# A change to a kernel

A Trainium2 kernel in Tile. Each change is traced through the code before it is run; then its result is given, and at the end why.

## The inputs

From the reference program:

~~~python
D_MODEL = 1024
BATCH = 1
SEQ = 256
DEPTH = 2
HEAD_DIM = 64
ROPE_THETA = 10000.0
LN_EPS = 1e-5
A_HEADS = 8
IDX_HEADS = 8
IDX_DIM = 32
DSA_TOPK = 256
DSA_Q_BLOCK = 128
B_HEADS = 8
MOBA_BLOCK = 256
MOBA_TOPK = 3
MOBA_Q_CHUNK = 32
C_HEADS = 16
DILATED_CFG = ((128, 1), (512, 4), (2048, 16))
BAND_BLOCK = 128
D_FF = 2816
N_EXPERTS = 8
TOP_K = 2
D_FF_EXPERT = 3584
MOE_BLOCK = 256
DEEPNORM_ALPHA = (2 * DEPTH) ** 0.25
DEEPNORM_BETA = (8 * DEPTH) ** -0.25
N_EVEN = (DEPTH + 1) // 2
N_ODD = DEPTH // 2
EVEN_SPLITS = (A_HEADS * HEAD_DIM, HEAD_DIM, HEAD_DIM, IDX_HEADS * IDX_DIM, IDX_DIM, IDX_HEADS,
               B_HEADS * HEAD_DIM, B_HEADS * HEAD_DIM, B_HEADS * HEAD_DIM)
EVEN_IN = sum(EVEN_SPLITS)
EVEN_MIX = (A_HEADS + B_HEADS) * HEAD_DIM
ODD_MIX = C_HEADS * HEAD_DIM
ODD_IN = 3 * ODD_MIX
kernel_name = 'hybrid_dsa_moba_dilated_deepnorm_moe'
F32 = jnp.float32
_drawn_inputs = setup_inputs
def setup_inputs(seed: int = 0) -> dict:
    key = jax.random.key(seed)
    ks = jax.random.split(key, 20)
    def nrm(k, shape, scale):
        return jax.random.normal(k, shape, F32) * scale
    beta = DEEPNORM_BETA
    hd = HEAD_DIM
    even_col = jnp.concatenate([
        jnp.ones((A_HEADS * hd + hd,), F32), jnp.full((hd,), beta, F32),
        jnp.ones((IDX_HEADS * IDX_DIM + IDX_DIM + IDX_HEADS + 2 * B_HEADS * hd,), F32),
        jnp.full((B_HEADS * hd,), beta, F32)])
    odd_col = jnp.concatenate([jnp.ones((2 * ODD_MIX,), F32), jnp.full((ODD_MIX,), beta, F32)])
    d = D_MODEL
    return {
        'x': nrm(ks[0], (BATCH, SEQ, d), 1.0),
        'even_w_in': nrm(ks[1], (N_EVEN, d, EVEN_IN), d ** -0.5) * even_col,
        'even_w_out': nrm(ks[2], (N_EVEN, EVEN_MIX, d), EVEN_MIX ** -0.5 * beta),
        'even_ln1_g': 1.0 + nrm(ks[3], (N_EVEN, d), 0.02),
        'even_ln1_b': nrm(ks[4], (N_EVEN, d), 0.02),
        'even_w1': nrm(ks[5], (N_EVEN, d, D_FF), d ** -0.5),
        'even_w3': nrm(ks[6], (N_EVEN, d, D_FF), d ** -0.5),
        'even_w2': nrm(ks[7], (N_EVEN, D_FF, d), D_FF ** -0.5 * beta),
        'even_ln2_g': 1.0 + nrm(ks[8], (N_EVEN, d), 0.02),
        'even_ln2_b': nrm(ks[9], (N_EVEN, d), 0.02),
        'odd_w_in': nrm(ks[10], (N_ODD, d, ODD_IN), d ** -0.5) * odd_col,
        'odd_w_out': nrm(ks[11], (N_ODD, ODD_MIX, d), ODD_MIX ** -0.5 * beta),
        'odd_ln1_g': 1.0 + nrm(ks[12], (N_ODD, d), 0.02),
        'odd_ln1_b': nrm(ks[13], (N_ODD, d), 0.02),
        'odd_router': nrm(ks[14], (N_ODD, d, N_EXPERTS), d ** -0.5),
        'odd_w1': nrm(ks[15], (N_ODD, N_EXPERTS, d, D_FF_EXPERT), d ** -0.5),
        'odd_w3': nrm(ks[16], (N_ODD, N_EXPERTS, d, D_FF_EXPERT), d ** -0.5),
        'odd_w2': nrm(ks[17], (N_ODD, N_EXPERTS, D_FF_EXPERT, d), D_FF_EXPERT ** -0.5 * beta),
        'odd_ln2_g': 1.0 + nrm(ks[18], (N_ODD, d), 0.02),
        'odd_ln2_b': nrm(ks[19], (N_ODD, d), 0.02),
    }
def setup_inputs(seed=0):
    import zlib
    import numpy as np
    out = dict(_drawn_inputs(seed))
    spreads = {}
    factors = {}
    for name, (base, spread) in spreads.items():
        noise = np.random.default_rng([zlib.crc32(name.encode()), seed]).standard_normal(out[name].shape)
        drawn = base * np.exp(spread * noise) if base else spread * noise
        out[name] = __import__('jax').numpy.asarray(drawn.astype(out[name].dtype))
    for name, factor in factors.items():
        out[name] = (out[name] * factor).astype(out[name].dtype)
    return out
~~~

## The kernel

This version passes the check below. Parts that the changes do not touch are left out, as marked.

~~~python
from contextlib import ExitStack, nullcontext
import concourse.bass as bass
import concourse.tile as tile
from concourse import mybir
from concourse._compat import with_exitstack
F32 = mybir.dt.float32
F32R = mybir.dt.float32r
BF16 = mybir.dt.bfloat16
U32 = mybir.dt.uint32
I32 = mybir.dt.int32
AF = mybir.ActivationFunctionType
ALU = mybir.AluOpType
AX = mybir.AxisListType.X
PSUM = bass.MemoryType.PSUM
P = 128
D = 1024
T = 256
KT = D // P
HD = 64
NEG = -1e30
LN_EPS = 1e-5
DEPTH = 2
ALPHA = (2 * DEPTH) ** 0.25
D_FF = 2816
N_EXP = 8
D_FFE = 3584
DSA_K = 64
Q_A, K_A, V_A, I_Q, I_K, I_W, Q_B, K_B, V_B, E_IN = 0, 512, 576, 640, 896, 928, 936, 1448, 1960, 2472
C_ID, C_ZERO, C_TRI, C_D0, C_D1 = 0, 128, 256, 384, 512
C_C64, C_S64, C_C32, C_S32 = 768, 896, 1024, 1088
C_IOTA, C_PW, C_I8, C_UP, C_N = 1152, 1280, 1288, 1296, 1424
def constants():
    import numpy as np
    c = np.zeros((P, C_N), np.float32)
    p = np.arange(P)
    c[:, C_ID:C_ID + P] = np.eye(P)
    i, j = np.arange(T)[:, None], np.arange(T)[None, :]
    causal = j <= i
    neg = np.float32(NEG)
    c[:, C_TRI:C_TRI + P] = np.where(causal, np.float32(0), neg)[:P, :P]
    n = (causal & (i - j <= 128)).astype(np.int64)
    n += causal & ((i - j) % 4 == 0)
    n += causal & ((i - j) % 16 == 0)
    m = np.where(n > 0, np.float32(HD ** 0.5) * np.log(np.maximum(n, 1)).astype(np.float32), neg).astype(np.float32)
    c[:, C_D0:C_D0 + P] = m[:P, :P]
    c[:, C_D1:C_D1 + T] = m[P:, :]
    for dim, cc, cs in ((64, C_C64, C_S64), (32, C_C32, C_S32)):
        inv = np.float32(10000.0) ** (-np.arange(0, dim, 2, dtype=np.float32) / np.float32(dim))
        ang = np.arange(T, dtype=np.float32)[:, None] * inv[None, :]
        co, si = np.cos(ang), np.sin(ang)
        for h in range(2):
            s = slice(h * P, h * P + P)
            c[:, cc + h * dim:cc + (h + 1) * dim] = np.concatenate([co[s], co[s]], 1)
            c[:, cs + h * dim:cs + (h + 1) * dim] = np.concatenate([-si[s], si[s]], 1)
    c[:, C_IOTA:C_IOTA + P] = np.arange(1, P + 1)
    c[:, C_UP:C_UP + P] = (p[:, None] < p[None, :])
    c[:, C_PW] = -0.5
    c[:, C_PW + 1] = LN_EPS
    c[:, C_I8:C_I8 + 8] = np.arange(8)
    return c
def cols(n, m=4):
    return [(c, min(512, n - c), m) for c in range(0, n, 512)]
GRIDS = {
# ... lines 64 to 68 left out
ROWS = {n: {"even_w2": D_FF, "odd_w2": D_FFE}.get(n, D) for n in GRIDS}
def tiled(name, w):
    import numpy as np
    out = []
    for one in w:
        for c, n, m in GRIDS[name]:
            out.append(one[:, c:c + n].reshape(-1, m, P, n).transpose(0, 2, 1, 3).reshape(-1))
    return np.concatenate(out)
class Tiles:
    def __init__(self, name, ap, rows, base=0):
        self.grid, self.ap, self.rows, self.base = GRIDS[name], ap, rows, base
    def __getitem__(self, e):
        t = object.__new__(Tiles)
        t.grid, t.ap, t.rows = self.grid, self.ap, self.rows
        t.base = self.base + e * self.rows * sum(n for _, n, _ in self.grid)
        return t
    def at(self, r0, nr, c0, ncol):
        off = self.base
        for c, n, m in self.grid:
            if c <= c0 < c + n:
                break
            off += self.rows * n
        off += (r0 // m) * P * m * n + (r0 % m) * n + c0 - c
        if ncol == n:
            ap = [[m * n, P], [1, nr * n]]
        else:
            ap = [[m * n, P], [n, nr], [1, ncol]]
        return bass.AP(tensor=self.ap.tensor, offset=self.ap.offset + off, ap=ap)
@with_exitstack
def trunk(ctx: ExitStack, tc: tile.TileContext, a, out, R=6, WB=5, NF=16):
    nc = tc.nc
    V, A, G, TE = nc.vector, nc.scalar, nc.gpsimd, nc.tensor
    W = {n: Tiles(n, a[n], rows) for n, rows in ROWS.items()}
    cp = ctx.enter_context(tc.tile_pool(name="cp", bufs=1))
    rawp = ctx.enter_context(tc.tile_pool(name="rawp", bufs=1))
    wp = ctx.enter_context(tc.tile_pool(name="wp", bufs=WB))
    xp = ctx.enter_context(tc.tile_pool(name="xp", bufs=1))
    gbp = ctx.enter_context(tc.tile_pool(name="gbp", bufs=2))
    fp = ctx.enter_context(tc.tile_pool(name="fp", bufs=1))
    sm = ctx.enter_context(tc.tile_pool(name="sm", bufs=4))
    acc_p = ctx.enter_context(tc.tile_pool(name="acc_p", bufs=4, space=PSUM))
    wk_p = ctx.enter_context(tc.tile_pool(name="wk_p", bufs=4, space=PSUM))
    uid, late = [0], []
    def nm(s):
        uid[0] += 1
        return f"{s}_{uid[0]}"
    def bank(pool, tag):
        return pool.tile([P, 512], F32, tag=tag, name=nm(tag))
    fa = lambda s: fp.tile([P, 512], F32, tag="f", name=nm(s), bufs=NF)
    fb = lambda s: fp.tile([P, 512], F32R, tag="f", name=nm(s), bufs=NF)
    def big(s, dt=F32):
        return rawp.tile([P, 2048], dt, tag=s, name=nm(s), bufs=1).rearrange("p (k t) -> p k t", k=KT)
    acc = lambda: bank(acc_p, "acc")
    wk = lambda: bank(wk_p, "wk")
    cst = cp.tile([P, C_UP], F32, name="cst")
    x0 = xp.tile([P, 2, D], F32, tag="x", name="x0", bufs=2)
    upb = cp.tile([P, 2 * P], BF16, name="upb")
    V.memset(upb, 1.0)
    nc.sync.dma_start(cst[:, :P], a["const"][:, :P])
    def load_x(h):
        nc.sync.dma_start(x0[:, h, :], a["x"][0, h * P:(h + 1) * P, :])
    def warm(ps, n):
        for _ in range(n):
            TE.matmul(ps[:, :2 * P], lhsT=upb[:, P:], rhs=upb, start=True, stop=True)
    load_x(0)
    ident = cst[:, C_ID:C_ID + P]
    def raw():
        slot = "raw"
        if late:
            slot = late.pop(0)
            if slot == "x":
                return xp.tile([P, 2 * D], F32, tag="x", name=nm("raw"), bufs=2)
            late.append(slot)
        return rawp.tile([P, 2048], F32, tag=slot, name=nm("raw"), bufs=R if slot == "raw" else 1)
    def load(w, r0, nr, c0, ncol):
        t = raw()
        v = t[:, :nr * ncol].rearrange("p (k f) -> p k f", k=nr)
        src = w.at(r0, nr, c0, ncol)
        nc.sync.dma_start(v if len(src.shape) == 3 else t[:, :nr * ncol], src)
        return v
    def parts(v, hi, lo, by):
        A.activation(hi, v, AF.Copy)
        by.tensor_sub(lo, v, hi.bitcast(F32))
        return hi, lo
    def split(v, by=V):
        _, k, n = v.shape
        t = [wp.tile([P, 1024], F32R, tag=q, name=nm(q)) for q in ("hi", "lo")]
        return parts(v, *(q[:, :k * n].rearrange("p (k f) -> p k f", k=k) for q in t), by)
    def mm3(o, sh, sl, wh, wl, first, last):
        TE.matmul(o, lhsT=sh, rhs=wh, start=first, stop=False)
        TE.matmul(o, lhsT=sh, rhs=wl, start=False, stop=False)
        TE.matmul(o, lhsT=sl, rhs=wh, start=False, stop=last)
    def pieces(w, c0, ncol, n, m=4):
        for r in range(0, KT, m):
            v = load(w, r, m, c0, ncol)
            for q in range(0, m, n):
                yield (r + q, *split(v[:, q:q + n, :]))
    def ahead(w, c0, ncol, r=0):
        v = load(w, r, 4, c0, ncol)
        if r == 0:
            return [(q, *parts(v[:, q:q + 1, :], *(fb(x).rearrange("p (k f) -> p k f", k=1)[:, :, :ncol] for x in ("hi", "lo")), G))
                    for q in range(4)]
        return [(r + q, *split(v[:, q:q + 2, :], G)) for q in (0, 2)]
    def products(o, s, k, wh, wl, late=False):
        n = wh.shape[2]
        if late:
            for j in range(wh.shape[1]):
                for q in range(2):
                    TE.matmul(o[:, :n], lhsT=s(k + j)[q], rhs=wh[:, j, :], start=k + j + q == 0, stop=False)
            for j in range(wh.shape[1]):
                TE.matmul(o[:, :n], lhsT=s(k + j)[0], rhs=wl[:, j, :], start=False, stop=k + j == KT - 1)
            return
        for j in range(wh.shape[1]):
            sh, sl = s(k + j)
            mm3(o[:, :n], sh, sl, wh[:, j, :], wl[:, j, :], k + j == 0, k + j == KT - 1)
    def up(outs, w, c0, ncol, sta, ws=None, between=None):
        if ws is None:
            for q in pieces(w, c0, ncol, 2):
                for o, s in zip(outs, sta):
                    products(o, s, *q)
                yield
        else:
            for i in range(len(sta)):
                for q in ws:
                    products(outs[i], sta[i], *q)
                if i == 0 and between:
                    between()
    def run(*gens):
        for g in gens:
            yield from g
    def step(g, n=1):
        for _ in range(n):
            next(g, None)
    def end(g):
        for _ in g:
            pass
    def bcast(w, q=nc.gpsimd):
        t = gbp.tile([P, D], F32, tag="gb", name=nm("gb"))
        q.dma_start(t, bass.AP(tensor=w.tensor, offset=w.offset, ap=[[0, P], [1, D]]))
        return t
    def to_T(x, h, th, tl):
        for g in range(0, KT, 4):
            ps = wk()
            for j in range(4):
                TE.transpose(ps[:, j * P:(j + 1) * P], x[:, (g + j) * P:(g + j + 1) * P], ident)
            pv = ps.rearrange("p (k t) -> p k t", k=4)
            oh = th[h][:, g:g + 4, :]
            A.activation(oh, pv, AF.Copy)
            V.tensor_sub(tl[h][:, g:g + 4, :], pv, oh.bitcast(F32))
    def layer_norm(xin, f, gt, bt, xo):
        st = sm.tile([P, 2, 6], F32, tag="st", name=nm("st"), bufs=2)
        z = [xo[:, d * 512:d * 512 + 512] for d in range(2)]
        for d in range(2):
            V.scalar_tensor_tensor(z[d], xin[:, d * 512:d * 512 + 512], ALPHA, f[d], op0=ALU.mult, op1=ALU.add)
            V.bn_stats(st[:, d, :], z[d])
        return norm(z, st, gt, bt, xo)
    def norm(z, st, gt, bt, xo):
        mv = sm.tile([P, 2], F32, tag="mv", name=nm("mv"))
        V.bn_aggr(mv, st.rearrange("p a b -> p (a b)"))
        ve = sm.tile([P, 1], F32, tag="ve", name=nm("ve"))
        V.tensor_scalar(ve, mv[:, 1:2], LN_EPS, None, op0=ALU.add)
        rs = sm.tile([P, 1], F32, tag="rs", name=nm("rs"))
# ... lines 231 to 237 left out
        return i.ins, pw.ins
    def rope(dst, ps, h, nh, dim, cc, cs):
        hf = dim // 2
        co = cst[:, cc + h * dim:cc + (h + 1) * dim].unsqueeze(1).broadcast_to([P, nh, dim])
        s0 = cst[:, cs + h * dim:cs + h * dim + hf].unsqueeze(1).broadcast_to([P, nh, hf])
        s1 = cst[:, cs + h * dim + hf:cs + (h + 1) * dim].unsqueeze(1).broadcast_to([P, nh, hf])
        t = fa("rt")[:, :nh * dim].rearrange("p (n d) -> p n d", n=nh)
        V.tensor_mul(t[:, :, :hf], ps[:, :, hf:], s0)
        V.tensor_mul(t[:, :, hf:], ps[:, :, :hf], s1)
        V.tensor_mul(dst, ps, co)
        V.tensor_add(dst, dst, t)
    def blocks_T(src, nb, dst, b0, h):
        ps = wk()
        for j in range(nb):
            TE.transpose(ps[:, j * P:(j + 1) * P], src[:, j * P:(j + 1) * P], ident)
        A.activation(dst[:, b0:b0 + nb, h * P:(h + 1) * P],
                     ps[:, :nb * P].rearrange("p (k t) -> p k t", k=nb), AF.Copy)
    def heads(hs, oh, ol, more=0):
        def scores(two):
            ss = [wk(), wk()]
            for f, t, n in ((0, P, P), (P, T, T)):
                for s, (pair, e, qT, kT, vs, m0, m1) in zip(ss, two):
                    r = slice(e * HD, (e + 1) * HD)
                    TE.matmul(s[:, f:f + n], lhsT=qT[r, f:t], rhs=kT[r, :n], start=True, stop=True)
            return ss
        def probs(hd, s):
            pair, e, qT, kT, vs, m0, m1 = hd
            sb = fa("sb")[:, :P + T]
            mx = sm.tile([P, 2], F32, tag="mx", name=nm("mx"))
# ... lines 267 to 271 left out
            su = sm.tile([P, 2], F32, tag="su", name=nm("su"))
            A.activation(sb[:, :P], sb[:, :P], AF.Exp, bias=mx[:, 0:1], scale=-1.0, accum_out=su[:, 0:1])
            A.activation(sb[:, P:], sb[:, P:], AF.Exp, bias=mx[:, 1:2], scale=-1.0, accum_out=su[:, 1:2])
            rc = sm.tile([P, 2], F32, tag="rc", name=nm("rc"))
# ... lines 276 to 279 left out
        def turned(e, s, sb):
            for j in range(3):
                TE.transpose(s[:, j * P:(j + 1) * P], sb[:, j * P:(j + 1) * P], ident)
            pb = fa("pb")[:, :P + T]
            (A.copy if e == 0 else V.tensor_copy)(pb, s[:, :P + T])
            return pb
        def values(two, ss, pbs):
            pair = two[0][0]
            for h, js in ((1, (0, 1)), (0, (0,))):
                for j in js:
                    for e, (hd, pb) in enumerate(zip(two, pbs)):
                        TE.matmul(ss[h][e * HD:(e + 1) * HD, 3 * P:], lhsT=hd[4][j], rhs=pb[:, (h + j) * P:(h + j + 1) * P],
                                  start=j == 0, stop=j == js[-1])
                o, c = ss[h][:, 3 * P:], slice(h * P, (h + 1) * P)
                A.activation(oh[:, pair, c], o, AF.Copy)
                V.tensor_sub(ol[:, pair, c], o, oh[:, pair, c].bitcast(F32))
        pairs = [hs[i:i + 2] for i in range(0, len(hs), 2)]
        begun = []
        def begin():
            if pairs:
                two = pairs.pop(0)
                ss = scores(two)
                begun.append((two, ss, [probs(hd, s) for hd, s in zip(two, ss)]))
        for _ in range(1 + more):
            begin()
        while begun:
# ... lines 306 to 316 left out
            else:
                yield
    def out_proj(w, oh, ol, accs, groups):
        n = 0
        for g in groups:
# ... lines 322 to 334 left out
    def new_xT():
        return [[xp.tile([P, KT, P], F32R, tag=f"xT{q}{h}", name=nm("xT")) for h in range(2)] for q in range(2)]
    def halves(th, tl):
        return [lambda k, h=h: (th[h][:, k, :], tl[h][:, k, :]) for h in range(2)]
    w_in = W["even_w_in"][0]
    xTh, xTl = new_xT()
    sta = halves(xTh, xTl)
    ps = [acc(), acc()]
# ... lines 343 to 364 left out
    iw = sm.tile([P, 2, 8], F32, tag="iw", name="iw", bufs=1)
# ... lines 366 to 382 left out
    rt = cp.tile([P, KT, N_EXP], F32, name="rt")
    up_f = fa("up")[:, :P]
    nc.sync.dma_start(up_f, a["const"][:, C_UP:])
    V.tensor_copy(upb[:, :P], up_f)
    def proj_heads(w, c0, dst, b0, ws=None, between=None):
        ps = [acc(), acc()]
        yield from up(ps, w, c0, 512, sta, ws, between)
        for h in range(2):
            q = fa("qr").rearrange("p (n d) -> p n d", n=8)
            rope(q, ps[h].rearrange("p (n d) -> p n d", n=8), h, 8, HD, C_C64, C_S64)
            blocks_T(q.rearrange("p n d -> p (n d)"), 4, dst, b0, h)
    def proj_v(w, c0, dst, o0):
        ps = [acc(), acc()]
        yield from up(ps, w, c0, 512, sta)
        for h in range(2):
            A.activation(dst[:, h, o0:o0 + 512], ps[h], AF.Copy)
    tri0 = cst[:, C_TRI:C_TRI + P]
    def index(h):
# ... lines 401 to 417 left out
        for i in range(DSA_K // 8):
            m8 = sm.tile([P, 8], F32, tag="m8", name=nm("m8"))
# ... lines 420 to 425 left out
    def weave(main, filler, n=1):
        for _ in main:
            step(filler, n)
    def weave2(main, filler, limit):
        n = 0
        for i, _ in enumerate(main):
            if i % 3 == 2 and n < limit:
                step(filler)
                n += 1
# ... lines 435 to 437 left out
    def head_list(pairs, qT, kT, vv, m0, m1):
        return [(i, e, qT[:, i, :], kT[:, i, :], [vv[:, h, i * P + e * HD:i * P + (e + 1) * HD] for h in range(2)],
                 m0, m1) for i in pairs for e in range(2)]
# ... lines 441 to 451 left out
    w1, w3, w2 = W["even_w1"][0], W["even_w3"][0], W["even_w2"][0]
# ... lines 453 to 459 left out
    accs = [[acc(), acc()] for h in range(2)]
    op = out_proj(W["even_w_out"][0], oh, ol, accs, [(4, 5), (6, 7), (0, 1, 2, 3)])
    ws = ahead(w1, *chunks[0])
# ... lines 463 to 465 left out
    def finish_ln(accs, xin, gt, bt):
        xo = xp.tile([P, 2, D], F32, tag="x", name=nm("x"), bufs=2)
        th, tl = new_xT()
        layer_norm(xin[:, 0, :], accs[0], gt, bt, xo[:, 0, :])
        to_T(xo[:, 0, :], 0, th, tl)
        i = layer_norm(xin[:, 1, :], accs[1], gt, bt, xo[:, 1, :])
        return xo, halves(th, tl), lambda: to_T(xo[:, 1, :], 1, th, tl), i
    x1, sta, rest, (behind, _) = finish_ln(accs, x0, g1, b1)
    def swiglu(items, ws, between=None, behind=None, next_ws=None, tail=False):
        def gate_T(it, g):
            n = it[4]
            gs = []
            for q in g:
                pt = wk()
                for j in range(n // P):
                    TE.transpose(pt[:, j * P:(j + 1) * P], q[:, j * P:(j + 1) * P], ident)
                gh, gl = fb("gh"), fb("gl")
                A.activation(gh[:, :n], pt[:, :n], AF.Copy)
                V.tensor_sub(gl[:, :n], pt[:, :n], gh[:, :n].bitcast(F32))
                gs.append((gh, gl))
            return gs
        def down(it, gs, fill=iter(())):
            w1, w3, w2, c0, n, sta, accs, first, last, pre, post = it
            nr = n // P
            accs = accs()
            for r in range(0, nr, 2) if not last else [0]:
                ws = []
                m = 1 if tail and it is items[-1] else 2
                for q in range(r, nr if last else r + 2, m):
                    v = load(w2, c0 // P + q, m, 0, D)
                    ws += [split(v[:, j:j + 1, :]) for j in range(m)]
                for i, (gh, gl) in enumerate(gs):
                    for d in range(2):
                        for j, (wh, wl) in enumerate(ws):
                            s = slice((r + j) * P, (r + j + 1) * P)
                            c = slice(d * 512, (d + 1) * 512)
                            mm3(accs[i][d], gh[:, s], gl[:, s], wh[:, 0, c], wl[:, 0, c],
                                first and r + j == 0, last and r + j == nr - 1)
                            step(fill)
            end(fill)
            if post:
                post()
        prev = after = None
        for it in items:
# ... lines 510 to 513 left out
            if fill:
# ... lines 515 to 518 left out
                else:
                    end(fill)
            sta = sta()
            p1 = [wk() for _ in sta]
            u = up(p1, w1, c0, n, sta, ws, between)
            step(u, 2)
            if prev:
                gs = gate_T(*prev)
            end(u)
            s = [fa("sl") for _ in sta]
# ... lines 529 to 531 left out
            if prev and not held:
                down(prev[0], gs)
            p3 = [wk() for _ in sta]
            with tc.issue_after(behind) if ws else nullcontext():
                end(up(p3, w3, c0, n, sta))
            ws = None
            if held:
                down(prev[0], gs)
            for q, p in zip(s, p3):
                V.tensor_mul(q[:, :n], q[:, :n], p[:, :n])
# ... lines 542 to 545 left out
    accs = [[acc(), acc()] for h in range(2)]
    odd_in = W["odd_w_in"][0]
    ws = swiglu([(w1, w3, w2, c0, n, lambda: sta, lambda: accs, i == 0, i == len(chunks) - 1, None, None)
            for i, (c0, n) in enumerate(chunks)], ws, rest, behind, lambda r=0: ahead(odd_in, 0, 512, r))
    x2, sta, rest, (behind, _) = finish_ln(accs, x1, g2, b2)
# ... lines 551 to 556 left out
    ol = big("ol", F32R)
    def proj(g, ws=None, between=None):
        return run(proj_heads(w_in, g * 512, qT, 4 * g, ws, between), proj_heads(w_in, D + g * 512, kT, 4 * g),
                   proj_v(w_in, 2 * D + g * 512, vv, g * 512))
# ... lines 561 to 563 left out
    p1 = proj(1)
    weave(dil(range(4), 0), p1)
    end(p1)
    accs = [[acc(), acc()] for h in range(2)]
    op = out_proj(W["odd_w_out"][0], oh, ol, accs, [(0, 1), (2, 3), (4, 5, 6, 7)])
    w1, w3, w2 = (W[q] for q in ("odd_w1", "odd_w3", "odd_w2"))
    ws = ahead(w1[0], 0, 512)
# ... lines 571 to 574 left out
    x3 = xp.tile([P, 2, D], F32, tag="x", name="x3", bufs=2)
# ... lines 576 to 578 left out
    mask, slot, top = [], [], []
    pw2 = wk()
    io8 = cst[:, C_I8:C_I8 + 8]
    xh, xl = ([t.rearrange("p k t -> p (k t)") for t in q] for q in new_xT())
    for h in range(2):
# ... lines 584 to 595 left out
        with tc.issue_after(behind):
            ls = sm.tile([P, 8], F32, tag="ls", name=nm("ls"), bufs=2)
            V.tensor_copy(ls, lg[:, :8])
            m8 = sm.tile([P, 8], F32, tag="m8", name=nm("m8"))
            i8 = sm.tile([P, 8], U32, tag="i8", name=nm("i8"), bufs=2)
            V.max(m8, ls)
            V.max_index(i8, m8, ls)
            fi = sm.tile([P, 8], F32, tag="fi", name=nm("fi"), bufs=2)
            V.tensor_copy(fi, i8)
            mb = [cp.tile([P, 8], BF16, name=nm("mb")) for _ in range(2)]
# ... lines 606 to 612 left out
    for h in range(2):
        pc = acc()
# ... lines 615 to 620 left out
        mk = sm.tile([P, 8], F32, tag="mk", name=nm("mk"), bufs=2)
        V.tensor_add(mk, mask[h][0], mask[h][1])
        s = cp.tile([P, 8], F32, name=nm("slot"))
        behind = V.scalar_tensor_tensor(s, pc[:, :8], 1.0, mk, op0=ALU.add, op1=ALU.mult).ins
        slot.append(s)
    pc = acc()
    mms = [m for q in mask for m in q]
    for i, m in enumerate(mms):
        TE.matmul(pc[:, :8], lhsT=upb[:, P:], rhs=m, start=i == 0, stop=i == len(mms) - 1)
    count = cp.tile([P, 8], F32, name="count")
    most = cp.tile([1, 1], I32, name="most")
    mx = sm.tile([1, 1], F32, tag="gs", name="mx")
    gg = []
    with tc.issue_after(behind):
        V.tensor_copy(count, pc[:, :8])
        V.tensor_reduce(mx, count[0:1, :], axis=AX, op=ALU.max)
        V.tensor_copy(most, mx)
        for h in range(2):
            m8 = top[h]
            d = sm.tile([P, 4], F32, tag="d", name=nm("d"), bufs=2)
            V.tensor_sub(d[:, 0:1], m8[:, 1:2], m8[:, 0:1])
            A.activation(d[:, 1:2], d[:, 0:1], AF.Exp)
            V.tensor_scalar(d[:, 2:3], d[:, 1:2], 1.0, None, op0=ALU.add)
            V.reciprocal(d[:, 3:4], d[:, 2:3])
            V.tensor_mul(d[:, 2:3], d[:, 1:2], d[:, 3:4])
            gt = cp.tile([P, 8], F32, name=nm("gt"))
            V.tensor_scalar(gt, mask[h][0], d[:, 3:4], None, op0=ALU.mult)
            V.scalar_tensor_tensor(gt, mask[h][1], d[:, 2:3], gt, op0=ALU.mult, op1=ALU.add)
            t = cp.tile([P, 8, 2], F32R, name=nm("gg"))
            A.activation(t[:, :, 0], gt, AF.Copy)
            V.tensor_sub(t[:, :, 1], gt, t[:, :, 0].bitcast(F32))
            gg.append(t)
    zacc = [[acc(), acc()] for h in range(2)]
    def residual():
        identr = fb("identr")[:, :P]
        A.activation(identr, ident, AF.Copy)
        for h in range(2):
            for d in range(2):
                v = x3[:, h, d * 512:(d + 1) * 512]
                hi, lo = fb("xa"), fb("xb")
                A.activation(hi, v, AF.Copy, scale=ALPHA)
                V.scalar_tensor_tensor(lo, v, ALPHA, hi.bitcast(F32), op0=ALU.mult, op1=ALU.subtract)
                TE.matmul(zacc[h][d], lhsT=identr, rhs=hi, start=True, stop=False)
                TE.matmul(zacc[h][d], lhsT=identr, rhs=lo, start=False, stop=False)
    iota = cst[:, C_IOTA:C_IOTA + P]
    state = {}
    new_y = lambda: xp.tile([P, 2, D], F32R, tag="x", name=nm("y"), bufs=2)
    def overflow():
        ws = [raw() for _ in range(2)]
        fs = [fa("more") for _ in range(4)] + [fb("more") for _ in range(2)]
        ys, m = new_y(), fs[3]
        with tc.If(nc.values_load(most, min_val=0, max_val=T) > P):
            over, nth, n = [m[:, 8 * i:8 * i + 8] for i in range(3)]
            V.tensor_scalar(over, count, P + 0.5, None, op0=ALU.is_gt)
            V.tensor_copy(n[:, 0:1], over[:, 0:1])
            for i in range(1, N_EXP):
                V.tensor_add(n[:, i:i + 1], n[:, i - 1:i], over[:, i:i + 1])
            V.tensor_mul(nth, n, over)
            for r in range(3):
                more(r, nth, m[:, 32:64], *ws, *fs, ys)
    def more(r, nth, m, wa, xg, wd0, wd1, g, _, fo, fg, ys):
        wd = wd0, wd1
        g = g[:, :P]
        one, t, col = [m[:, 8 * i:8 * i + 8] for i in range(3)]
        V.tensor_scalar(one, nth, float(r + 1), None, op0=ALU.is_equal)
        def pick(dst, src):
            V.tensor_mul(t, src, one)
            V.tensor_reduce(dst, t, axis=AX, op=ALU.add)
        ei = sm.tile([1, 1], I32, tag="ei", name=nm("ei"), bufs=1)
        pick(col[:, 2:3], io8)
        V.tensor_copy(ei, col[0:1, 2:3])
        e = nc.values_load(ei, min_val=0, max_val=N_EXP - 1)
        oneh = fo[:, :T].rearrange("p (h s) -> p h s", h=2)
        gate = [fg[:, 2 * h:2 * h + 2] for h in range(2)]
        for h in range(2):
            pick(col[:, h:h + 1], slot[h])
            V.tensor_scalar(col[:, h:h + 1], col[:, h:h + 1], float(-P), None, op0=ALU.add)
            V.tensor_scalar(oneh[:, h, :], iota, col[:, h:h + 1], None, op0=ALU.is_equal)
            for i in range(2):
                pick(col[:, 3 + i:4 + i], gg[h][:, :, i].bitcast(F32))
            V.tensor_copy(gate[h], col[:, 3:5])
        for k in range(KT):
            ps = wk()
            for i, xs in enumerate((xh[0], xh[1], xl[0], xl[1])):
                TE.matmul(ps[:, :P], lhsT=xs[:, k * P:(k + 1) * P], rhs=oneh[:, i % 2, :], start=i == 0, stop=i == 3)
            V.tensor_copy(xg[:, k * P:(k + 1) * P], ps[:, :P])
        y = xg[:, D:]
        V.memset(y, 0.0)
        v1, v3 = (a[q].rearrange("e (c r p k f) -> e c r p k f", c=D_FFE // 512, r=2, p=P, k=4)
                  for q in ("odd_w1", "odd_w3"))
        v2 = a["odd_w2"].rearrange("e (c r p k d) -> e c r p k d", c=D_FFE // 512, r=2, p=P, k=2)
        with tc.For_i(0, D_FFE // 512, 1) as c:
            for q in range(4):
                more_block(e, c, q, v1, v3, v2, wa, wd, xg, y, g)
        add_up([y[:, :512], y[:, 512:]], *by_slot(oneh, gate, fo[:, T:]), ys)
    def more_block(e, c, q, v1, v3, v2, wa, wd, xg, y, g):
            for j, w in enumerate((v1, v3)):
                for r in range(2):
                    nc.gpsimd.dma_start(
                        wa[:, j * D + r * 512:j * D + (r + 1) * 512].rearrange("p (k f) -> p k f", k=4),
                        w[bass.ds(e, 1), bass.ds(c, 1), r, :, :, q * P:(q + 1) * P].rearrange("e c p k f -> p (e c k) f"))
            for d in range(2):
                nc.gpsimd.dma_start(wd[d], v2[bass.ds(e, 1), bass.ds(c, 1), q // 2, :, q % 2, d * 512:d * 512 + 512].rearrange(
                    "e c p d -> p (e c d)"))
            ps = wk()
            for j in range(2):
                for k in range(KT):
                    TE.matmul(ps[:, j * P:(j + 1) * P], lhsT=wa[:, j * D + k * P:j * D + (k + 1) * P],
                              rhs=xg[:, k * P:(k + 1) * P], start=k == 0, stop=k == KT - 1)
            A.activation(g, ps[:, :P], AF.Silu)
            V.tensor_mul(g, g, ps[:, P:T])
            for d in range(2):
                c = slice(d * 512, (d + 1) * 512)
                ps = wk()
                TE.matmul(ps, lhsT=g, rhs=wd[d], start=True, stop=True)
                V.tensor_add(y[:, c], y[:, c], ps)
    def gather(e):
        oneh = fb("oneh").rearrange("p (h j s) -> p h j s", h=2, j=2)
        for h in range(2):
            for j in range(2):
                V.tensor_scalar(oneh[:, h, j, :], iota, slot[h][:, e + j:e + j + 1], None, op0=ALU.is_equal)
        xg = []
        for k in range(KT):
            ps = wk()
            for i, xs in enumerate((xh, xl)):
                for h in range(2):
                    TE.matmul(ps[:, i * T:(i + 1) * T], lhsT=xs[h][:, k * P:(k + 1) * P],
                              rhs=oneh[:, h].rearrange("p j s -> p (j s)"), start=h == 0, stop=h == 1)
            t = fb("xg")
            yield
            (A.copy if k % 2 else V.tensor_copy)(t, ps)
            xg.append(t.rearrange("p (a s) -> p a s", a=2))
        state["xg"], state["oneh"] = xg, oneh
    def begin(e):
        if e % 2 == 0:
            yield from gather(e)
        j = e % 2
        ssl = slice(j * P, (j + 1) * P)
        xg, oneh = state["xg"], state["oneh"]
        state["sta", e] = [lambda k: (xg[k][:, 0, ssl], xg[k][:, 1, ssl])]
        state["ot", e] = by_slot(oneh[:, :, j, :], [g[:, e, :] for g in gg], fb("ot")[:, :T])
    def by_slot(oneh, gate, ot):
        gs = sm.tile([P, 1], F32, tag="gs", name=nm("gs"))
        ps = wk()
        for h in range(2):
            TE.transpose(ps[:, h * P:(h + 1) * P], oneh[:, h, :].bitcast(F32), ident)
        for h in range(2):
            TE.matmul(ps[:, T:T + 2], lhsT=oneh[:, h, :], rhs=gate[h], start=h == 0, stop=h == 1)
        A.activation(ot, ps[:, :T], AF.Copy)
        V.tensor_copy(gs, ps[:, T:T + 1])
        V.tensor_add(gs, gs, ps[:, T + 1:T + 2])
        return ot, gs
    def e_acc(e):
        if ("acc", e) not in state:
            state["acc", e] = [[wk(), wk()]]
        return state["acc", e]
    def add_up(ys, ot, gs, y, last=False):
        for d in range(2):
            c = slice(d * 512, (d + 1) * 512)
            p = ys[d]
            yh, yl = y[:, 0, c], y[:, 1, c]
            A.activation(yh, p, AF.Copy, scale=gs)
            V.scalar_tensor_tensor(yl, p, gs, yh.bitcast(F32), op0=ALU.mult, op1=ALU.subtract)
            for h in range(2):
                s = slice(h * P, (h + 1) * P)
                TE.matmul(zacc[h][d], lhsT=ot[:, s], rhs=yh, start=False, stop=False)
                TE.matmul(zacc[h][d], lhsT=ot[:, s], rhs=yl, start=False, stop=last)
    def combine(e):
        add_up(state["acc", e][0], *state["ot", e], new_y(), e == N_EXP - 1)
    items = []
    for e in range(N_EXP):
        ch = [(c, 512) for c in range(0, D_FFE, 512)]
        if e == N_EXP - 1:
            ch[-1:] = [(D_FFE - 512, 256), (D_FFE - 256, 256)]
        for i, (c, n) in enumerate(ch):
            first, last = i == 0, i == len(ch) - 1
            pre = (lambda e=e: begin(e) if e % 2 == 0 else end(begin(e))) if first else residual if e == 0 and i == 2 else overflow if (e, i) == (5, 1) else None
            items.append((w1[e], w3[e], w2[e], c, n, lambda e=e: state["sta", e], lambda e=e: e_acc(e), first, last,
                          pre, (lambda e=e: combine(e)) if last else None))
    swiglu(items, ws, behind=behind, tail=True)
    xo = xp.tile([P, 2, D], F32, tag="x", name="xo", bufs=2)
    stats = []
    for h in range(2):
        st, mv, ve, rs, nm_ = [sm.tile([P, n], F32, tag=q, name=nm(q), bufs=b)
# ... lines 805 to 825 left out
_INS = ["x", "even_w_in", "even_w_out", "even_ln1_g", "even_ln1_b", "even_w1", "even_w3", "even_w2", "even_ln2_g",
        "even_ln2_b", "odd_w_in", "odd_w_out", "odd_ln1_g", "odd_ln1_b", "odd_router", "odd_w1", "odd_w3", "odd_w2",
        "odd_ln2_g", "odd_ln2_b"]
def kernel(**inputs):
# ... lines 830 to 834 left out
    for name in _INS:
# ... lines 836 to 840 left out
        args[name] = nc.dram_tensor(f"in_{name}", v.shape, mybir.dt.from_np(v.dtype), kind="ExternalInput").ap()
    arrays["in_const"] = constants()
    args["const"] = nc.dram_tensor("in_const", (P, C_N), F32, kind="ExternalInput").ap()
    out = nc.dram_tensor("out_0", (1, T, D), F32, kind="ExternalOutput").ap()
# ... lines 845 to 849 left out
~~~

## The check

Each version is built for the chip and then run in the instruction-level simulator with its race detector on. The run must end, and the outputs must be finite and agree with the reference within bounds. A version can fail by a data race, a semaphore race, a deadlock, NaN or inf, wrong values, a read of memory that it has not written, or a refusal by the build. The simulator fills memory that was never written with NaN and refuses most reads of bytes that still belong to an earlier tile. Tile gives a tile its slot at its first write; tiles of one tag take their slots in the order in which the code first writes them, while other ready work may be reordered; a deadlock over slots is found when the kernel is built. The race detector takes semaphore waits and drains, with what follows from them, as order. Queue order serves between TensorE's matmuls and transposes, except in the row-tile case below; on another engine it does not order a compute instruction's write after an earlier compute instruction's read, whatever the distance. It also counts as data races, when nothing orders them, two engines on one PSUM bank and 32-partition quadrant, reads included; two matmuls from different row tiles of one tiling mode into one bank and quadrant; and two Pool instructions in which different Q7 cores both read or both write the same 16 partitions, the cores being counted from each operand's start partition. A wait on an engine's compute instruction covers its earlier compute instructions. Most reads of SBUF or PSUM bytes last written under another tensor's name are refused, padding included.

## Change 1, to the kernel above

~~~diff
--- before.py
+++ after.py
@@ -28,7 +28,9 @@
 Q_A, K_A, V_A, I_Q, I_K, I_W, Q_B, K_B, V_B, E_IN = 0, 512, 576, 640, 896, 928, 936, 1448, 1960, 2472
 C_ID, C_ZERO, C_TRI, C_D0, C_D1 = 0, 128, 256, 384, 512
 C_C64, C_S64, C_C32, C_S32 = 768, 896, 1024, 1088
-C_IOTA, C_PW, C_I8, C_UP, C_N = 1152, 1280, 1288, 1296, 1424
+C_IOTA, C_PW, C_I8, C_LIM, C_UP, C_N = 1152, 1280, 1288, 1296, 1304, 1432
+CAP = (128, 128, 128, 128, 64, 64, 64, 64)
+FIRST = 1 << 20
 def constants():
     import numpy as np
     c = np.zeros((P, C_N), np.float32)
@@ -57,6 +59,7 @@
     c[:, C_PW] = -0.5
     c[:, C_PW + 1] = LN_EPS
     c[:, C_I8:C_I8 + 8] = np.arange(8)
+    c[:, C_LIM:C_LIM + 8] = 8 * (np.array(CAP) + 1) - 0.5 + FIRST * (np.arange(8) == 0)
     return c
 def cols(n, m=4):
     return [(c, min(512, n - c), m) for c in range(0, n, 512)]
@@ -94,6 +97,22 @@
         else:
             ap = [[m * n, P], [n, nr], [1, ncol]]
         return bass.AP(tensor=self.ap.tensor, offset=self.ap.offset + off, ap=ap)
+class Picked(Tiles):
+    def __init__(self, name, ap, rows, number):
+        super().__init__(name, ap, rows)
+        self.number = number
+    def at(self, r0, nr, c0, ncol):
+        off = 0
+        for c, n, m in self.grid:
+            if c <= c0 < c + n:
+                break
+            off += self.rows * n
+        off += r0 // m * P * m * n
+        v = self.ap[bass.ds(self.number(), 1), off:off + P * m * n]
+        if ncol == n:
+            return v.rearrange("e (p x) -> p (e x)", p=P)[:, r0 % m * n:(r0 % m + nr) * n]
+        v = v.rearrange("e (p k f) -> p (e k) f", p=P, k=m)
+        return v[:, r0 % m:r0 % m + nr, c0 - c:c0 - c + ncol]
 @with_exitstack
 def trunk(ctx: ExitStack, tc: tile.TileContext, a, out, R=6, WB=5, NF=16):
     nc = tc.nc
@@ -193,6 +212,15 @@
                     products(outs[i], sta[i], *q)
                 if i == 0 and between:
                     between()
+    def up2(o, ws, c0, ncol, sta):
+        for r in (0, 4):
+            vs = [load(w, r, 4, c0, ncol) for w in ws]
+            for k in range(4):
+                for i, v in enumerate(vs):
+                    TE.matmul(o[i * 64:(i + 1) * 64, :ncol], lhsT=sta(r + k, i), rhs=v[:, k, :], start=r + k == 0,
+                              stop=r + k == KT - 1)
+                if k % 2:
+                    yield
     def run(*gens):
         for g in gens:
             yield from g
@@ -474,6 +502,12 @@
     def swiglu(items, ws, between=None, behind=None, next_ws=None, tail=False):
         def gate_T(it, g):
             n = it[4]
+            if isinstance(it[0], tuple):
+                pt, t = wk(), fa("gt")
+                for j in range(n // P):
+                    TE.transpose(pt[:, j * P:(j + 1) * P], g[0][:, j * P:(j + 1) * P], ident)
+                A.copy(t[:, :n], pt[:, :n])
+                return t
             gs = []
             for q in g:
                 pt = wk()
@@ -488,6 +522,21 @@
             w1, w3, w2, c0, n, sta, accs, first, last, pre, post = it
             nr = n // P
             accs = accs()
+            if isinstance(w1, tuple):
+                for r in range(0, nr, 2):
+                    ws = [load(w, c0 // P + r, 2, 0, D) for w in w2]
+                    for j in range(2):
+                        for d in range(2):
+                            for i, w in enumerate(ws):
+                                s = slice((r + j) * P + i * 64, (r + j) * P + (i + 1) * 64)
+                                TE.matmul(accs[0][d][i * 64:(i + 1) * 64, :], lhsT=gs[:, s],
+                                          rhs=w[:, j, d * 512:(d + 1) * 512], start=first and r + j == 0,
+                                          stop=last and r + j == nr - 1)
+                            step(fill)
+                end(fill)
+                if post:
+                    post()
+                return
             for r in range(0, nr, 2) if not last else [0]:
                 ws = []
                 m = 1 if tail and it is items[-1] else 2
@@ -520,7 +569,8 @@
                     end(fill)
             sta = sta()
             p1 = [wk() for _ in sta]
-            u = up(p1, w1, c0, n, sta, ws, between)
+            two = isinstance(w1, tuple)
+            u = up2(p1[0], w1, c0, n, sta[0]) if two else up(p1, w1, c0, n, sta, ws, between)
             step(u, 2)
             if prev:
                 gs = gate_T(*prev)
@@ -533,7 +583,7 @@
                 down(prev[0], gs)
             p3 = [wk() for _ in sta]
             with tc.issue_after(behind) if ws else nullcontext():
-                end(up(p3, w3, c0, n, sta))
+                end(up2(p3[0], w3, c0, n, sta[0]) if two else up(p3, w3, c0, n, sta))
             ws = None
             if held:
                 down(prev[0], gs)
@@ -627,14 +677,32 @@
     mms = [m for q in mask for m in q]
     for i, m in enumerate(mms):
         TE.matmul(pc[:, :8], lhsT=upb[:, P:], rhs=m, start=i == 0, stop=i == len(mms) - 1)
-    count = cp.tile([P, 8], F32, name="count")
-    most = cp.tile([1, 1], I32, name="most")
+    over, place = [cp.tile([P, 8], F32, name=q) for q in ("over", "place")]
+    tmp = fa("tmp")
+    key = tmp[:, :8]
+    pi = sm.tile([P, 8], U32, tag="i8", name="pi", bufs=2)
+    number = cp.tile([1, 8], I32, name="number")
+    most = number[:, 0:1]
     mx = sm.tile([1, 1], F32, tag="gs", name="mx")
-    gg = []
+    slot0, slots, gg = slot, [], []
+    def by_place(dst, src, which):
+        t = fa("pl")[:, :64].rearrange("p (q e) -> p q e", q=8)
+        V.tensor_mul(t, which, src.unsqueeze(1).broadcast_to([P, 8, 8]))
+        V.tensor_reduce(dst, t, axis=AX, op=ALU.add)
     with tc.issue_after(behind):
-        V.tensor_copy(count, pc[:, :8])
-        V.tensor_reduce(mx, count[0:1, :], axis=AX, op=ALU.max)
+        V.scalar_tensor_tensor(key, pc[:, :8], 8.0, io8, op0=ALU.mult, op1=ALU.add)
+        V.tensor_scalar(key[:, 0:1], key[:, 0:1], float(FIRST), None, op0=ALU.add)
+        m8 = sm.tile([P, 8], F32, tag="m8", name=nm("m8"))
+        V.max(m8, key)
+        V.max_index(pi, m8, key)
+        V.tensor_copy(place, pi)
+        V.tensor_copy(number, place[0:1, :])
+        V.tensor_tensor(over, m8, cst[:, C_LIM:C_LIM + 8], op=ALU.is_gt)
+        V.tensor_reduce(mx, over[0:1, :], axis=AX, op=ALU.max)
         V.tensor_copy(most, mx)
+        which = fa("which")[:, :64].rearrange("p (q e) -> p q e", q=8)
+        V.tensor_tensor(which, place.unsqueeze(2).broadcast_to([P, 8, 8]), io8.unsqueeze(1).broadcast_to([P, 8, 8]),
+                        op=ALU.is_equal)
         for h in range(2):
             m8 = top[h]
             d = sm.tile([P, 4], F32, tag="d", name=nm("d"), bufs=2)
@@ -643,12 +711,16 @@
             V.tensor_scalar(d[:, 2:3], d[:, 1:2], 1.0, None, op0=ALU.add)
             V.reciprocal(d[:, 3:4], d[:, 2:3])
             V.tensor_mul(d[:, 2:3], d[:, 1:2], d[:, 3:4])
-            gt = cp.tile([P, 8], F32, name=nm("gt"))
+            gt, gs = [tmp[:, 16 * h + 8 * i:16 * h + 8 * i + 8] for i in (1, 2)]
+            q = cp.tile([P, 8], F32, name=nm("slots"))
             V.tensor_scalar(gt, mask[h][0], d[:, 3:4], None, op0=ALU.mult)
             V.scalar_tensor_tensor(gt, mask[h][1], d[:, 2:3], gt, op0=ALU.mult, op1=ALU.add)
+            by_place(gs, gt, which)
+            by_place(q, slot0[h], which)
+            slots.append(q)
             t = cp.tile([P, 8, 2], F32R, name=nm("gg"))
-            A.activation(t[:, :, 0], gt, AF.Copy)
-            V.tensor_sub(t[:, :, 1], gt, t[:, :, 0].bitcast(F32))
+            A.activation(t[:, :, 0], gs, AF.Copy)
+            V.tensor_sub(t[:, :, 1], gs, t[:, :, 0].bitcast(F32))
             gg.append(t)
     zacc = [[acc(), acc()] for h in range(2)]
     def residual():
@@ -669,32 +741,35 @@
         ws = [raw() for _ in range(2)]
         fs = [fa("more") for _ in range(4)] + [fb("more") for _ in range(2)]
         ys, m = new_y(), fs[3]
-        with tc.If(nc.values_load(most, min_val=0, max_val=T) > P):
-            over, nth, n = [m[:, 8 * i:8 * i + 8] for i in range(3)]
-            V.tensor_scalar(over, count, P + 0.5, None, op0=ALU.is_gt)
+        with tc.If(nc.values_load(most, min_val=0, max_val=1) > 0):
+            nth, n = [m[:, 8 * i:8 * i + 8] for i in range(2)]
             V.tensor_copy(n[:, 0:1], over[:, 0:1])
             for i in range(1, N_EXP):
                 V.tensor_add(n[:, i:i + 1], n[:, i - 1:i], over[:, i:i + 1])
             V.tensor_mul(nth, n, over)
-            for r in range(3):
+            for r in range(4):
                 more(r, nth, m[:, 32:64], *ws, *fs, ys)
     def more(r, nth, m, wa, xg, wd0, wd1, g, _, fo, fg, ys):
         wd = wd0, wd1
         g = g[:, :P]
-        one, t, col = [m[:, 8 * i:8 * i + 8] for i in range(3)]
+        one, t, col, t2 = [m[:, 8 * i:8 * i + 8] for i in range(4)]
         V.tensor_scalar(one, nth, float(r + 1), None, op0=ALU.is_equal)
         def pick(dst, src):
             V.tensor_mul(t, src, one)
             V.tensor_reduce(dst, t, axis=AX, op=ALU.add)
         ei = sm.tile([1, 1], I32, tag="ei", name=nm("ei"), bufs=1)
-        pick(col[:, 2:3], io8)
+        pick(col[:, 2:3], place)
         V.tensor_copy(ei, col[0:1, 2:3])
         e = nc.values_load(ei, min_val=0, max_val=N_EXP - 1)
         oneh = fo[:, :T].rearrange("p (h s) -> p h s", h=2)
         gate = [fg[:, 2 * h:2 * h + 2] for h in range(2)]
+        for q, cap in enumerate(CAP):
+            if q == 0 or cap != CAP[q - 1]:
+                V.memset(t2[:, q:], float(cap))
+        pick(col[:, 5:6], t2)
         for h in range(2):
-            pick(col[:, h:h + 1], slot[h])
-            V.tensor_scalar(col[:, h:h + 1], col[:, h:h + 1], float(-P), None, op0=ALU.add)
+            pick(col[:, h:h + 1], slots[h])
+            V.tensor_sub(col[:, h:h + 1], col[:, h:h + 1], col[:, 5:6])
             V.tensor_scalar(oneh[:, h, :], iota, col[:, h:h + 1], None, op0=ALU.is_equal)
             for i in range(2):
                 pick(col[:, 3 + i:4 + i], gg[h][:, :, i].bitcast(F32))
@@ -712,7 +787,7 @@
         with tc.For_i(0, D_FFE // 512, 1) as c:
             for q in range(4):
                 more_block(e, c, q, v1, v3, v2, wa, wd, xg, y, g)
-        add_up([y[:, :512], y[:, 512:]], *by_slot(oneh, gate, fo[:, T:]), ys)
+        add_up([y[:, :512], y[:, 512:]], *by_slot(oneh, gate, 1, fo[:, T:]), ys)
     def more_block(e, c, q, v1, v3, v2, wa, wd, xg, y, g):
             for j, w in enumerate((v1, v3)):
                 for r in range(2):
@@ -734,41 +809,70 @@
                 ps = wk()
                 TE.matmul(ps, lhsT=g, rhs=wd[d], start=True, stop=True)
                 V.tensor_add(y[:, c], y[:, c], ps)
-    def gather(e):
-        oneh = fb("oneh").rearrange("p (h j s) -> p h j s", h=2, j=2)
+    def gather(qs):
+        n = len(qs) * P
+        oneh = fb("oneh")[:, :2 * n].rearrange("p (h j s) -> p h j s", h=2, s=P)
         for h in range(2):
-            for j in range(2):
-                V.tensor_scalar(oneh[:, h, j, :], iota, slot[h][:, e + j:e + j + 1], None, op0=ALU.is_equal)
+            for j, q in enumerate(qs):
+                s = slot0[h][:, 0:1] if q == 0 else slots[h][:, q:q + 1]
+                V.tensor_scalar(oneh[:, h, j, :], iota, s, None, op0=ALU.is_equal)
         xg = []
         for k in range(KT):
             ps = wk()
             for i, xs in enumerate((xh, xl)):
                 for h in range(2):
-                    TE.matmul(ps[:, i * T:(i + 1) * T], lhsT=xs[h][:, k * P:(k + 1) * P],
+                    TE.matmul(ps[:, i * n:(i + 1) * n], lhsT=xs[h][:, k * P:(k + 1) * P],
                               rhs=oneh[:, h].rearrange("p j s -> p (j s)"), start=h == 0, stop=h == 1)
-            t = fb("xg")
             yield
-            (A.copy if k % 2 else V.tensor_copy)(t, ps)
-            xg.append(t.rearrange("p (a s) -> p a s", a=2))
-        state["xg"], state["oneh"] = xg, oneh
-    def begin(e):
-        if e % 2 == 0:
-            yield from gather(e)
-        j = e % 2
-        ssl = slice(j * P, (j + 1) * P)
-        xg, oneh = state["xg"], state["oneh"]
-        state["sta", e] = [lambda k: (xg[k][:, 0, ssl], xg[k][:, 1, ssl])]
-        state["ot", e] = by_slot(oneh[:, :, j, :], [g[:, e, :] for g in gg], fb("ot")[:, :T])
-    def by_slot(oneh, gate, ot):
+            if k * n % T == 0:
+                t = fb("xg")
+            v = t[:, k * n % T * 2:][:, :2 * n]
+            (A.copy if k % 2 else V.tensor_copy)(v, ps[:, :2 * n])
+            xg.append(v.rearrange("p (a s) -> p a s", a=2))
+        for j, q in enumerate(qs):
+            ssl = slice(j * P, (j + 1) * P)
+            state["sta", q] = [lambda k, ssl=ssl: (xg[k][:, 0, ssl], xg[k][:, 1, ssl])]
+            state["oneh", q] = oneh[:, :, j, :]
+    def gather2(q):
+        oneh = fb("oneh")[:, :2 * P].rearrange("p (h s) -> p h s", h=2)
+        for h in range(2):
+            for j in range(2):
+                V.tensor_scalar(oneh[:, h, j * 64:(j + 1) * 64], iota[:, :64], slots[h][:, q + j:q + j + 1], None,
+                                op0=ALU.is_equal)
+        xg = []
+        for g in range(0, KT, 4):
+            ps = wk()
+            for k in range(g, g + 4):
+                for i, xs in enumerate((xh[0], xh[1], xl[0], xl[1])):
+                    TE.matmul(ps[:, (k - g) * P:(k - g + 1) * P], lhsT=xs[:, k * P:(k + 1) * P], rhs=oneh[:, i % 2, :],
+                              start=i == 0, stop=i == 3)
+                yield
+            t = fa("xg")
+            (V.tensor_copy if g else A.copy)(t, ps)
+            xg.append(t)
+        state["sta", q] = [lambda k, j: xg[k // 4][:, k % 4 * P + j * 64:][:, :64]]
+        state["oneh", q] = oneh
+    def begin(qs):
+        if CAP[qs[0]] == 64:
+            yield from gather2(qs[0])
+        elif ("sta", qs[0]) not in state:
+            yield from gather(qs)
+        q = qs[0]
+        n = P // CAP[q]
+        state["ot", q] = by_slot(state["oneh", q], [g[:, q:q + n, :].rearrange("p a b -> p (a b)") for g in gg], n,
+                                 fb("ot")[:, :T])
+    def by_slot(oneh, gate, n, ot):
         gs = sm.tile([P, 1], F32, tag="gs", name=nm("gs"))
         ps = wk()
         for h in range(2):
             TE.transpose(ps[:, h * P:(h + 1) * P], oneh[:, h, :].bitcast(F32), ident)
         for h in range(2):
-            TE.matmul(ps[:, T:T + 2], lhsT=oneh[:, h, :], rhs=gate[h], start=h == 0, stop=h == 1)
+            TE.matmul(ps[:, T:T + 2 * n], lhsT=oneh[:, h, :], rhs=gate[h], start=h == 0, stop=h == 1)
         A.activation(ot, ps[:, :T], AF.Copy)
-        V.tensor_copy(gs, ps[:, T:T + 1])
-        V.tensor_add(gs, gs, ps[:, T + 1:T + 2])
+        for j in range(n):
+            r, c = slice(j * P // n, (j + 1) * P // n), T + 2 * j
+            V.tensor_copy(gs[r, :], ps[r, c:c + 1])
+            V.tensor_add(gs[r, :], gs[r, :], ps[r, c + 1:c + 2])
         return ot, gs
     def e_acc(e):
         if ("acc", e) not in state:
@@ -785,18 +889,37 @@
                 s = slice(h * P, (h + 1) * P)
                 TE.matmul(zacc[h][d], lhsT=ot[:, s], rhs=yh, start=False, stop=False)
                 TE.matmul(zacc[h][d], lhsT=ot[:, s], rhs=yl, start=False, stop=last)
-    def combine(e):
-        add_up(state["acc", e][0], *state["ot", e], new_y(), e == N_EXP - 1)
+    def combine(e, last):
+        add_up(state["acc", e][0], *state["ot", e], new_y(), last)
+    def picked(q):
+        if q == 0:
+            return [W[n][0] for n in ("odd_w1", "odd_w3", "odd_w2")]
+        got = []
+        def at():
+            if not got:
+                got.append(nc.values_load(number[0:1, q:q + 1], engines=[mybir.EngineType.SP], min_val=0,
+                                          max_val=N_EXP - 1))
+            return got[0]
+        return [Picked(n, a[n], ROWS[n], at) for n in ("odd_w1", "odd_w3", "odd_w2")]
     items = []
-    for e in range(N_EXP):
+    order = [[0], [6, 7], [1, 2], [2], [4, 5], [3]]
+    for j, qs in enumerate(order):
+        q = qs[0]
         ch = [(c, 512) for c in range(0, D_FFE, 512)]
-        if e == N_EXP - 1:
+        if j == len(order) - 1:
             ch[-1:] = [(D_FFE - 512, 256), (D_FFE - 256, 256)]
+        ws3 = list(zip(picked(q), picked(q + 1))) if CAP[q] == 64 else picked(q)
         for i, (c, n) in enumerate(ch):
             first, last = i == 0, i == len(ch) - 1
-            pre = (lambda e=e: begin(e) if e % 2 == 0 else end(begin(e))) if first else residual if e == 0 and i == 2 else overflow if (e, i) == (5, 1) else None
-            items.append((w1[e], w3[e], w2[e], c, n, lambda e=e: state["sta", e], lambda e=e: e_acc(e), first, last,
-                          pre, (lambda e=e: combine(e)) if last else None))
+            pre = None
+            if first:
+                pre = (lambda qs=qs: end(begin(qs))) if q == 2 else lambda qs=qs: begin(qs)
+            elif (j, i) == (0, 2):
+                pre = residual
+            elif (j, i) == (3, 1):
+                pre = overflow
+            items.append((*ws3, c, n, lambda q=q: state["sta", q], lambda q=q: e_acc(q), first, last, pre,
+                          (lambda q=q, l=j == len(order) - 1: combine(q, l)) if last else None))
     swiglu(items, ws, behind=behind, tail=True)
     xo = xp.tile([P, 2, D], F32, tag="x", name="xo", bufs=2)
     stats = []
~~~

### Trace

1. Hunks in order.
 - Constants: `C_LIM` is 8 columns at 1296, `C_UP` becomes 1304, `C_N` 1432; `CAP` and `FIRST` are new, and the limit row is filled in `constants()`.
 - `Picked`: weight access by a register-held expert number.
 - `up2`: F32 matmuls for two experts into the two partition halves of one bank, with two raw tiles per load.
 - `gate_T` and `down`: a branch for tuples of weights.
 - Two call sites choose `up2`.
 - Routing: `over`, `place`, `number`, `tmp` (tag f), `which`/`pl` (tag f), `pi` (tag i8), a third `m8`, and permuted `slots`/`gg`.
 - `overflow`/`more`: four rounds, `t2`, and subtraction of the cap.
 - `gather`, `gather2`, `begin`, `by_slot`, `combine`, `picked`, and six item groups.

2. Constants. `cst` is `[P, C_UP]` = 1304 columns, so it covers C_LIM at 1296..1303. `a["const"][:, C_UP:]` is 1432 − 1304 = 128 columns, which matches `up_f`. The DMA for the rest of `cst` is left out; the passing `cst[:, C_I8...]` needs it to cover columns from 128 upwards, and only symbolic bounds can be expected there. SBUF growth is one more 32-byte unit for `cst` and one for `place`; `number` replaces `most`, and `slots` replaces the two `gt` tiles. Small.

3. Sort key. `key` = 8·count + e, with 2^20 added in column 0. At 2^20 fp32 steps by 0.125, so integers and the −0.5 limit are exact. Keys are distinct, so `V.max`/`V.max_index` give a permutation, and place 0 is always expert 0. Does the limit cut at the right count? With count = cap, 8·cap + 7 < 8·cap + 7.5; with cap + 1, 8·cap + 8 is above. Correct, also at place 0, where both sides carry 2^20.

4. `number` and `most` share a byte range: `most = number[:, 0:1]`. The copy of all eight comes first, then `V.tensor_copy(most, mx)` overwrites column 0. Does anybody need expert number 0 there? `picked(0)` returns the static `W[n][0]`, so no. Columns 1..7 are written before any SP read, and Tile adds the wait. The load bounds 0..1 for `most` and 0..7 for the others hold.

5. Permutation. `which[q,e]` is 1 where place[q] = e; `by_place` multiplies by src along e and reduces the innermost axis. `dst` is `[P,8]`. The slices of `tmp` are 0:8, then 8:24 and 24:40 for h = 0 and 1: disjoint, each written before being read. `gg` and `slots` are therefore by place; `gather` for q = 0 uses `slot0[h][:, 0:1]`, the same value.

6. Ring slots. Tag f has 16. `ahead` holds 8 tiles from its r = 0 part; `tmp`, `which` and one or two `pl` make about 12, and their readers need no later f tile but `pl`. Next, `gather([0])` writes one `oneh` and four `xg`: with n = 128, `k * n % T == 0` at k = 0, 2, 4, 6, offsets 0 and 256. With 8 held, that is 13, `ot` 14. The old gather needed eight `xg`. `m8`: two in `top` plus the new one is three of four. `i8`: the third use takes the first slot after its copy into `fi`. No cycle is seen.

7. Overflow at (3,1), i.e. place 2. Live f: eight `xg` from `gather([1,2])`, `ot`, the previous `sl`, plus six `fs` = 16. That equals the limit; the old point (5,1) also had 8 + 1 + 1 + 6. `oneh` has had its last read in `by_slot`. It fits.

8. PSUM. `up2` writes `o[0:64]` and `o[64:128]` of one bank, both with K = 128 from partition 0. Do the two interleaved groups clear each other? The Trainium skill's PSUM page states that `first_mm` clears the bank only on the quadrants written, and 0–63 and 64–127 are disjoint quadrants. These are column tiles of one row tile, so the row-tile collision does not apply either. `down` does the same in both `accs[0][d]` banks. All 128 partitions are written before Silu or `add_up` reads them. In `gather2` four groups share a bank, but each ends before the next starts.

9. wk banks: during a fill two are held by `e_acc`, one by `ps` in `gather2`, and the last serves `by_slot` afterwards. Four suffice. The exact fill placement in swiglu is left out. A tuple `down` gives 2·2·2 = 8 steps for eight yields, and `end(fill)` finishes it before `post`.

10. `Picked.at`. odd_w1: grid chunks of 512, m = 4, as the `v1` factorisation shows; chunk c adds rows·n, and r0 = 4 adds P·4·512. `e (p x) -> p (e x)` gives `[P, 2048]`, which matches `t[:, :nr * ncol]`. The final 256-wide chunks take the 3-D branch, with c0 − c = 256 for the last. odd_w2: n = 1024, m = 2; the tail's one-row loads use `r0 % m * n`. All stay in bounds. The SP value is loaded once per closure, before its first DMA; for place 2 it is used again after the If, and nothing printed rewrites that register.

11. Operands. `up2`: F32 `xg` slice `[P,64]`, F32 raw weights, 512 columns, one bank. In `gather2` hi and lo are summed in PSUM, so `xg` is the full F32 value. `down`: `gs[:, s]` takes 64 slots per expert, starting at 0 or 64 of each 128 block, agreeing with `oneh` columns. `by_slot`, n = 2: gate is `[P,4]`, rows 0–63 read T..T+1, rows 64–127 read T+2..T+3, so `gs` is wholly written. ScalarE and VectorE both read that bank; the Tile dependency orders them.

12. Could overflow need more than four rounds? With 512 assignments, all of places 4–7 over needs at least 7·65 = 455, leaving no room for a count of 129 elsewhere. Three small plus two large exceeds 512 too (258 + 5·65 or, with expert 0, 258 + 5·65). Two small plus three large: 387 + 130 = 517. One small plus four large also fails. Four is enough. A small place holds at most 128, so 64 extra slots suffice; the second pass offers 128. `m[:, 32:64]` splits into four eights, `t2` included; `col` uses indices 0..5.

13. Accumulation: `residual` at (0,2) starts `zacc` before the first combine, and the sixth group passes `last=True`. The order list covers places 0, 6, 7, 1, 2, 4, 5, 3 once each.

14. Weighing: no fault found. The riskiest access is the SP weight load with a register-held expert number, closed by the write of `number` before `values_load` and by the bounds of `Picked.at`. Next is the two-expert bank, closed by disjoint quadrants. Left over are unseen swiglu lines and register handling round the If. The forecast is a pass.

Verdict before the run: it passes the check (chance of passing: 80 in 100).

### Result

The version deadlocked.

~~~text
DeadlockException: Deadlock detected!
Tile gs_1598_7368 (needed by I-7132, BassTileConditionalBlock from kernel.py::744) is waiting for a slot of tag 'gs' of pool 'sm' (bufs=4); only 1 of that tag's slots is held (by gs_1529_6931), but this control-flow block can't start until as many are free as its body uses.
Tile hi_1689_8194 (needed by I-8196, InstActivation from kernel.py::169) is waiting for a slot of tag 'hi' of pool 'wp' (bufs=5); all of that tag's slots are held by hi_1671_8133, hi_1673_8143, hi_1679_8164, hi_1681_8174, hi_1687_8190.
If the tiles on a line above must be live at the same time, raise bufs= for their tag or give some of them another tag.
  line 968, in kernel: with tile.TileContext(nc) as tc:
~~~

## Trying a fix

The first line of the message says that the `tc.If` block cannot start: it needs `gs_1598_7368`, tag `gs` has 4 slots in `sm`, and `gs_1529_6931` holds one. Each `more` calls `by_slot`, which makes one `gs` tile. `for r in range(3)` needed 3 beside the held one, exactly 4; `for r in range(4)` needs 4, so 5 in all. The held tile is likely place 2's, made in `begin` at (3,0) and read only by `combine` at the end of that group, after the block. Later `wk` tiles queue behind the block's own, so their products, the five `hi` tiles and that `combine` wait too. A repair can let the block start beside one held `gs`. Four rounds are needed, so the rounds put the value in `col[:, 6:7]`, unused in the scratch that `more` already has: no slot, no space.

~~~diff
--- before.py
+++ after.py
@@ -788,5 +788,5 @@
             for q in range(4):
                 more_block(e, c, q, v1, v3, v2, wa, wd, xg, y, g)
-        add_up([y[:, :512], y[:, 512:]], *by_slot(oneh, gate, 1, fo[:, T:]), ys)
+        add_up([y[:, :512], y[:, 512:]], *by_slot(oneh, gate, 1, fo[:, T:], col[:, 6:7]), ys)
     def more_block(e, c, q, v1, v3, v2, wa, wd, xg, y, g):
             for j, w in enumerate((v1, v3)):
@@ -862,6 +862,7 @@
         state["ot", q] = by_slot(state["oneh", q], [g[:, q:q + n, :].rearrange("p a b -> p (a b)") for g in gg], n,
                                  fb("ot")[:, :T])
-    def by_slot(oneh, gate, n, ot):
-        gs = sm.tile([P, 1], F32, tag="gs", name=nm("gs"))
+    def by_slot(oneh, gate, n, ot, gs=None):
+        if gs is None:
+            gs = sm.tile([P, 1], F32, tag="gs", name=nm("gs"))
         ps = wk()
         for h in range(2):
~~~

The block now takes no `gs` slot, so the held tile no longer stops it. Column 6 of `col` has no other user: `pick` fills 0 to 5, and `t2` starts two columns later. `by_slot` writes it on all 128 partitions before `add_up` reads it, and Tile orders the next round's write. SBUF does not grow. The risk is a fault hidden behind the deadlock: tag `f` stands at 16 of 16 by the recount, and the expert registers and two-expert banks have not run yet. Chance of passing: 75 in 100.

The patched version passed the check.

The pass confirms that the block fits once its rounds take no `gs` slot, with nothing hidden behind it that the check finds; the patched version was not run on a chip. It does not show whose tile was held, nor that the `tc.If` branch was taken. The patch cures the fault for the check and keeps all four rounds. The rounds now share one column instead of separate tiles. A tag of their own would also let the block start, given room for it in SBUF; that was not run.

## Why change 1 failed

Before the change three rounds and one tile held for a later `combine` made exactly the four of `sm`; the fourth round took the sum to five. That `combine` reads `wk` tiles that queue behind the block's own, so `combine` cannot go first.

On a chip. The build stops while the instructions are being ordered, so no program exists and nothing reaches a chip.

The trace in hindsight. Step 7 asked the right question, whether the block fits beside what is live, but counted only tag `f`: "It fits." Step 12 then took the rounds as a question of arithmetic on token counts ("Four is enough"). Step 11 went through `by_slot` and found `gs` "wholly written" without counting its slots. No step counted the `gs` tiles of the rounds: step 6, which goes through ring slots, names only `f`, `m8` and `i8`.

The printed code showed the sum: `bufs=4` on `sm`, one `gs` per `by_slot`, four calls inside the `tc.If`, and one `state["ot", q]` tile kept until `combine`.

Step 12 also has a wrong number. Three small places over with two large ones, neither of them expert 0, need 258 + 4·65 = 518, not 258 + 5·65. It still exceeds 512, so four rounds do suffice. Step 14 inherited the omission.

To carry over. When a change adds rounds inside a `tc.If` body, count for every tag the slots the body takes (one per tile, at most `bufs`: `ei`, with `bufs=1`, serves all four rounds of the patched version), and add those held across the block by readers that come after it. The sum must stay within `bufs`, since the block waits for the slots before it starts.
